# A change to a kernel

A Trainium2 kernel in Tile. Each change is traced through the code before it is run; then its result is given, and at the end why.

## The inputs

From the reference program:

~~~python
D_MODEL = 1024
BATCH = 1
SEQ = 512
DEPTH = 1
CHUNK = 64
D_MIX = D_MODEL
D_RNN = D_MIX // 2
RNN_BLOCKS = 8
RNN_BLOCK = D_RNN // RNN_BLOCKS
CONV_WIDTH = 4
RG_C = 8.0
N_HEADS = 8
HEAD_DIM = 64
D_ATTN = N_HEADS * HEAD_DIM
IDX_HEADS = 8
IDX_DIM = 64
TOPK_KEYS_MAX = 256
Q_BLOCK = 128
N_EXPERTS = 32
TOPK_EXPERTS = 4
D_FF = D_MODEL
SWIGLU_ALPHA = 1.702
SWIGLU_LIMIT = 7.0
MOE_BLOCK = 256
EPS = 1e-6
IN_SPLITS = [D_RNN, D_RNN, D_ATTN, D_ATTN, D_ATTN, IDX_HEADS * IDX_DIM, IDX_DIM, IDX_HEADS]
D_IN = sum(IN_SPLITS)
kernel_name = "hybrid_rglru_dsa_moe_adaln"
_drawn_inputs = setup_inputs
def setup_inputs(seed: int = 0) -> dict:
    key = jax.random.key(seed)
    ks = jax.random.split(key, 26)
    f32 = jnp.float32
    L = DEPTH
    def nrm(k, shape, scale):
        return jax.random.normal(k, shape, f32) * scale
    a_c = jax.random.uniform(ks[12], (L, D_RNN), f32, 0.81, 0.998)
    sig = a_c ** (1.0 / RG_C)
    return {
        "x": nrm(ks[0], (BATCH, SEQ, D_MODEL), 1.0),
        "c": nrm(ks[1], (BATCH, D_MODEL), 1.0),
        "w_ada": nrm(ks[2], (L, D_MODEL, 6 * D_MODEL), 0.5 * D_MODEL ** -0.5),
        "b_ada": nrm(ks[3], (L, 6 * D_MODEL), 0.02),
        "norm1_g": 1.0 + nrm(ks[4], (L, D_MODEL), 0.02),
        "w_in": nrm(ks[5], (L, D_MODEL, D_IN), D_MODEL ** -0.5),
        "conv_w": nrm(ks[6], (L, CONV_WIDTH, D_RNN), CONV_WIDTH ** -0.5),
        "conv_b": nrm(ks[7], (L, D_RNN), 0.02),
        "w_rg_a": nrm(ks[8], (L, RNN_BLOCKS, RNN_BLOCK, RNN_BLOCK), RNN_BLOCK ** -0.5),
        "b_rg_a": nrm(ks[9], (L, D_RNN), 0.02),
        "w_rg_x": nrm(ks[10], (L, RNN_BLOCKS, RNN_BLOCK, RNN_BLOCK), RNN_BLOCK ** -0.5),
        "b_rg_x": nrm(ks[11], (L, D_RNN), 0.02),
        "lru_lambda": jnp.log(sig) - jnp.log1p(-sig),
        "q_norm_g": 1.0 + nrm(ks[13], (L, HEAD_DIM), 0.02),
        "k_norm_g": 1.0 + nrm(ks[14], (L, HEAD_DIM), 0.02),
        "kidx_norm_g": 1.0 + nrm(ks[15], (L, IDX_DIM), 0.02),
        "rg_out_g": 1.0 + nrm(ks[16], (L, D_RNN), 0.02),
        "attn_out_g": 1.0 + nrm(ks[17], (L, D_ATTN), 0.02),
        "w_out": nrm(ks[18], (L, D_MIX, D_MODEL), D_MIX ** -0.5),
        "norm2_g": 1.0 + nrm(ks[19], (L, D_MODEL), 0.02),
        "w_router": nrm(ks[20], (L, D_MODEL, N_EXPERTS), D_MODEL ** -0.5),
        "b_router": nrm(ks[21], (L, N_EXPERTS), 0.01),
        "w1": nrm(ks[22], (L, N_EXPERTS, D_MODEL, 2 * D_FF), D_MODEL ** -0.5),
        "b1": nrm(ks[23], (L, N_EXPERTS, 2 * D_FF), 0.02),
        "w2": nrm(ks[24], (L, N_EXPERTS, D_FF, D_MODEL), D_FF ** -0.5),
        "b2": nrm(ks[25], (L, N_EXPERTS, D_MODEL), 0.02),
    }
def setup_inputs(seed=0):
    import zlib
    import numpy as np
    out = dict(_drawn_inputs(seed))
    spreads = {}
    factors = {'norm1_g': 3.487,
     'conv_b': 3.69,
     'b_rg_a': 8.0,
     'b_rg_x': 8.0,
     'q_norm_g': 8.0,
     'k_norm_g': 8.0,
     'kidx_norm_g': 4.812,
     'rg_out_g': 8.0,
     'attn_out_g': 8.0,
     'norm2_g': 3.954,
     'b_router': 7.618,
     'b1': 8.0,
     'b2': 43.744}
    for name, (base, spread) in spreads.items():
        noise = np.random.default_rng([zlib.crc32(name.encode()), seed]).standard_normal(out[name].shape)
        drawn = base * np.exp(spread * noise) if base else spread * noise
        out[name] = __import__('jax').numpy.asarray(drawn.astype(out[name].dtype))
    for name, factor in factors.items():
        out[name] = (out[name] * factor).astype(out[name].dtype)
    return out
~~~

## The kernel

This version passes the check below.

~~~python
from contextlib import ExitStack
import concourse.bass as bass
import concourse.tile as tile
from concourse import mybir
from concourse._compat import with_exitstack
F32 = mybir.dt.float32
F32R = mybir.dt.float32r
BF = mybir.dt.bfloat16
I32 = mybir.dt.int32
AF = mybir.ActivationFunctionType
OP = mybir.AluOpType
AX = mybir.AxisListType
PSUM = bass.MemoryType.PSUM
DRAM = bass.MemoryType.DRAM
S, D, H, HD, E, FF = 512, 1024, 8, 64, 32, 1024
NT = S // 128
KD = D // 128
EPS = 1e-6
NEG = -1.0e30
GONE = -3.0e38
LIMIT = 7.0
GLU_MAX = 6.9999532
CAP = 128
ARENA = 191
SLOT = 16
MAGIC = float(0x5F1FFFF9)
def at(ap, off, dims):
    return bass.AP(tensor=ap.tensor, offset=ap.offset + off, ap=dims)
@with_exitstack
def layer(ctx, tc, x, c, w_ada, b_ada, norm1_g, w_in, conv_w, conv_b, w_rg_a, b_rg_a, w_rg_x, b_rg_x,
          lru_lambda, q_norm_g, k_norm_g, kidx_norm_g, rg_out_g, attn_out_g, w_out, norm2_g,
          w_router, b_router, w1, b1, w2, b2, out, dbg=None):
    nc = tc.nc
    V, A, T, G = nc.vector, nc.scalar, nc.tensor, nc.gpsimd
    dbg = dbg or {}
    def dump(name, t):
        if name in dbg:
            nc.gpsimd.dma_start(dbg[name], t)
    const = ctx.enter_context(tc.tile_pool(name="const", bufs=1))
    dram = ctx.enter_context(tc.tile_pool(name="dram", bufs=1, space=DRAM))
    psp = ctx.enter_context(tc.tile_pool(name="psp", bufs=1, space=PSUM))
    base = (nc.sbuf_usable_end - ARENA * 1024) // 1024 * 1024
    views = {}
    h2_d = dram.tile([S, D], F32, name="h2_d")
    mod_d = dram.tile([4, D], F32, name="mod_d")
    out_rows = out[0]
    bk = [psp.tile([128, 512], F32, name=f"bank{i}") for i in range(8)]
    turn = {}
    def bank(*which):
        n = turn[which] = turn.get(which, -1) + 1
        return bk[which[n % len(which)]]
    def mem(kb, *shape, dt=F32):
        n = 1
        for d in shape:
            n *= d
        key = (kb, n, dt)
        if key not in views:
            assert kb * 1024 % 32 == 0 and kb * 1024 + n * (2 if dt == BF else 4) <= ARENA * 1024
            views[key] = nc.alloc_sbuf_tensor_at(f"mem{len(views)}", [128, n], dt, offset=base + int(kb * 1024)).ap()
        v = views[key]
        if len(shape) > 1:
            names = "abcd"[:len(shape)]
            v = v.rearrange(f"p ({' '.join(names)}) -> p {' '.join(names)}", **dict(zip(names, shape)))
        return v
    def pair(kb, blocks, n, per, src):
        step = per * n / 256
        raw = [mem(kb + step * j, per, n) for j in range(blocks // per)]
        for j, t in enumerate(raw):
            src(t, slice(j * per, j * per + per))
        return raw, [mem(kb + step * j, per, n, dt=F32R) for j in range(blocks // per)]
    R = [SLOT * i for i in range(7)]
    hh, hl = mem(R[5], KD, S, dt=F32R), mem(R[6], KD, S, dt=F32R)
    qiT = mem(R[3], H, S, dt=F32R)
    zq, zk = mem(R[3], NT, 512), mem(R[3] + 8, NT, 512)
    yR, yT = mem(R[4], 4, S), mem(R[4] + 8, 4, S)
    zv = mem(112, NT, 512)
    kiwi = mem(120, NT, HD + H)
    whi_at = (121.125, 131.375)
    wrt, cs32 = mem(139.375, KD, E), mem(140.375, KD, 32)
    xn = mem(141.625, NT, D)
    xr_gx = mem(141.625, 8, S + 3)
    xrp, gx = xr_gx[:, 0:4, :], xr_gx[:, 4:8, 0:S]
    kih, kil = mem(157.75, S, dt=F32R), mem(159.75, S, dt=F32R)
    score = [mem(161.75 + 2 * j, S) for j in range(2)]
    rls = [mem(165.75 + 2 * j, S) for j in range(2)]
    masks = mem(169.75, 1280)
    mask = [masks[:, 64 * i * (i + 1):64 * (i + 1) * (i + 2)] for i in range(NT)]
    kh = mem(141.625, H, S, dt=F32R)
    kl = mem(161.75, 4, S, dt=F32R)
    qT = mem(174.75, H, S, dt=F32R)
    Ps = [mem(121.125 + 2 * j, S) for j in range(4)]
    PTs = [mem(129.125 + 2 * j, 4, 128) for j in range(4)]
    part = mem(R[6], NT, D)
    g1r, A2r, sh2r, h2 = [mem(R[0] + 4 * j, D) for j in range(4)]
    sqB = mem(137.125, 4, 128)
    x2T = mem(157.75, KD, 128)
    jp = mem(187, 128, dt=I32)
    G.iota(jp, pattern=[[1, 128]], base=0, channel_multiplier=-1)
    ident = const.tile([128, 128], F32)
    V.tensor_scalar(ident, jp, 0.0, None, op0=OP.is_equal)
    later = const.tile([128, 128], BF)
    V.tensor_scalar(later, jp, 0.0, None, op0=OP.is_gt)
    onesb = const.tile([128, 128], BF)
    V.memset(onesb, 1.0)
    ones = const.tile([128, 1], F32)
    V.memset(ones, 1.0)
    slots = const.tile([128, 128], BF)
    G.iota(slots, pattern=[[1, 128]], base=0, channel_multiplier=0, allow_small_or_imprecise_dtypes=True)
    pcol = const.tile([128, 1], F32)
    G.iota(pcol, pattern=[[0, 1]], base=0, channel_multiplier=1, allow_small_or_imprecise_dtypes=True)
    fold = const.tile([128, E], F32)
    V.tensor_add(fold, ident[:, 0:32], ident[:, 32:64])
    V.tensor_add(fold, fold, ident[:, 64:96])
    V.tensor_add(fold, fold, ident[:, 96:128])
    g2r = const.tile([128, D], F32)
    def rstd_of(ss, n, name, t=None):
        if t is None:
            t = const.tile([128, 3, ss.shape[-1]], F32, name=name)
        v, y, q = t[:, 0], t[:, 1], t[:, 2]
        V.tensor_scalar(v, ss, 1.0 / n, EPS, op0=OP.mult, op1=OP.add)
        yi = y.bitcast(I32)
        V.tensor_scalar(yi, v.bitcast(I32), 1, None, op0=OP.logical_shift_right)
        V.tensor_scalar(yi, yi, -1.0, MAGIC, op0=OP.mult, op1=OP.add)
        for a, b in ((0.703952253, 0.703952253 * 2.38924456), (0.5, 1.5), (0.5, 1.5)):
            V.scalar_tensor_tensor(q, y, -a, v, op0=OP.mult, op1=OP.mult)
            V.tensor_mul(q, q, y)
            V.scalar_tensor_tensor(y, q, b, y, op0=OP.add, op1=OP.mult)
        return y
    def hilo(hi, lo, src, sub=None):
        A.copy(hi, src)
        (sub or V).tensor_sub(lo, src, hi)
    def mm3(p, ah, al, bh, bl, k, n):
        T.matmul(p, ah, bh, start=(k == 0), stop=False)
        T.matmul(p, al, bh, start=False, stop=False)
        T.matmul(p, ah, bl, start=False, stop=(k == n - 1))
    nc.sync.dma_start(xn, x[0].rearrange("(i p) d -> p i d", p=128))
    cc = const.tile([128, KD], F32)
    nc.scalar.dma_start(cc, at(c, 0, [[KD, 128], [1, KD]]))
    bcols = const.tile([128, 3, KD], F32)
    nc.scalar.dma_start(bcols[:, 0, :], at(b_ada, D, [[KD, 128], [1, KD]]))
    nc.scalar.dma_start(bcols[:, 1, :], at(b_ada, 0, [[KD, 128], [1, KD]]))
    nc.scalar.dma_start(bcols[:, 2, :], at(norm1_g, 0, [[KD, 128], [1, KD]]))
    wa_v = w_ada[0].rearrange("(p k) n -> p k n", k=KD)
    wi_v = w_in[0].rearrange("(p k) n -> p k n", k=KD)
    ada = [mem(R[3 + j], 4, D) for j in range(4)]
    def load_ada(v, k, n):
        t = ada[2 * (1 - v) + k // 4]
        nc.sync.dma_start(t[:, k % 4:k % 4 + n], wa_v[:, k:k + n, v * D:(v + 1) * D])
    load_ada(1, 0, 4)
    load_ada(1, 4, 4)
    load_ada(0, 0, 4)
    sv = mem(188, 128)[0:43]
    r0 = 0
    for src, n in ((conv_w, 16), (conv_b, 4), (b_rg_a, 4), (b_rg_x, 4), (lru_lambda, 4), (rg_out_g, 4), (attn_out_g, 4)):
        nc.scalar.dma_start(sv[r0:r0 + n, :], at(src, 0, [[128, n], [1, 128]]))
        r0 += n
    for src in (q_norm_g, k_norm_g, kidx_norm_g):
        nc.scalar.dma_start(sv[r0:r0 + 1, :], at(src, 0, [[0, 1], [0, 2], [1, 64]]))
        r0 += 1
    def load_vki(t, ks):
        nc.sync.dma_start(t[:, :, 0:256], wi_v[:, ks, 2304:2560])
        nc.sync.dma_start(t[:, :, 256:328], wi_v[:, ks, 3072:3144])
    def load_in(kb, c0, n=512):
        return pair(kb, KD, n, 2, lambda t, ks: nc.sync.dma_start(t, wi_v[:, ks, c0:c0 + n]))
    def part_of(t, a, b):
        return [v[:, :, a:b] for v in t[0]], [v[:, :, a:b] for v in t[1]]
    ss = const.tile([128, NT], F32)
    for i in range(NT):
        A.activation(mem(R[0] + 4 * i, D), xn[:, i, :], AF.Square, accum_out=ss[:, i:i + 1])
    w_vki = pair(R[2], KD, 328, 2, load_vki)
    for k in range(4, 8):
        load_ada(0, k, 1)
    w_qi = load_in(R[0], 2560)
    w_xr = load_in(R[1], 0)
    cs = const.tile([128, KD], F32)
    A.activation(cs, cc, AF.Tanh, scale=0.5)
    V.scalar_tensor_tensor(cs, cs, 1.0, cc, op0=OP.add, op1=OP.mult)
    V.tensor_scalar(cs32, cs[:, :, None].to_broadcast([128, KD, 32]), 0.5, None, op0=OP.mult)
    svt = const.tile([128, 43], F32)
    p0 = bank(7)
    T.transpose(p0[:, :43], sv, ident[:43, :43])
    V.tensor_copy(svt, p0[:, :43])
    V.tensor_scalar(svt[:, 20:28], svt[:, 20:28], 0.5, None, op0=OP.mult)
    cw = lambda j, b: svt[:, j * 4 + b:j * 4 + b + 1]
    cb = lambda b: svt[:, 16 + b:17 + b]
    bra = lambda b: svt[:, 20 + b:21 + b]
    brx = lambda b: svt[:, 24 + b:25 + b]
    grg = lambda b: svt[:, 32 + b:33 + b]
    gat = lambda b: svt[:, 36 + b:37 + b]
    gq, gk, gki = svt[:, 40:41], svt[:, 41:42], svt[:, 42:43]
    coef = const.tile([128, 4], F32)
    A.activation(coef, svt[:, 28:32], AF.Exp, scale=-1.0)
    A.activation(coef, coef, AF.Ln, bias=1.0)
    V.tensor_scalar(coef, coef, -4.0, None, op0=OP.mult)
    rs1 = rstd_of(ss, D, "rs1")
    for i in range(NT):
        V.tensor_scalar(xn[:, i, :], xn[:, i, :], rs1[:, i:i + 1], None, op0=OP.mult)
    pa = bank(6)
    for k in range(KD):
        for g in range(4):
            t = ada[2 * (g // 2) + k // 4][:, k % 4, :].rearrange("q (p j) -> q j p", j=KD)
            T.matmul(pa[32 * g:32 * g + 32, :], cs32[:, k, :], t[:, 4 * (g % 2):4 * (g % 2) + 4, :],
                     start=(k == 0), stop=(k == KD - 1))
    ada1 = mem(184.75, 512)
    V.tensor_copy(ada1, pa)
    pt = bank(7).rearrange("p (j m) -> p j m", j=4)
    for j in range(4):
        T.transpose(pt[:, j, :], ada1[:, j * 128:(j + 1) * 128], ident)
    A1 = const.tile([128, KD], F32)
    B1 = const.tile([128, KD], F32)
    for o, b, m in ((A1, 0, 0), (B1, 1, 64)):
        V.tensor_add(o.rearrange("p (g j) -> p g j", g=2), pt[:, :, m:m + 64:32].rearrange("p j g -> p g j"),
                     bcols[:, b, :].rearrange("p (g j) -> p g j", g=2))
    V.scalar_tensor_tensor(A1, A1, 1.0, bcols[:, 2, :], op0=OP.add, op1=OP.mult)
    for k in range(KD):
        p = bank(2, 3)
        for i in range(NT):
            T.transpose(p[:, i * 128:(i + 1) * 128], xn[:, i, k::KD], ident)
        h = mem(176.75 + 2 * (k % 4), S)
        V.tensor_scalar(h, p, A1[:, k:k + 1], B1[:, k:k + 1], op0=OP.mult, op1=OP.add)
        A.activation(hh[:, k, :], p, AF.Identity, scale=A1[:, k:k + 1], bias=B1[:, k:k + 1])
        (G if k % 2 else V).tensor_sub(hl[:, k, :], h, hh[:, k, :])
    npiece = [0]
    def split_in(raw, low, sub=None):
        npiece[0] += 1
        hi = mem(whi_at[(npiece[0] + 1) % 2], KD, raw[0].shape[2], dt=F32R)
        for q in range(4):
            hilo(hi[:, 2 * q:2 * q + 2], low[q], raw[q], sub)
        return hi, lambda k: low[k // 2][:, k % 2]
    def tok_piece(t, evac, sub=None):
        n = t[0][0].shape[2]
        hi, lo = split_in(*t, sub)
        for i in range(NT):
            p = bank(0, 1)
            sl = slice(i * 128, (i + 1) * 128)
            for k in range(KD):
                mm3(p[:, :n], hh[:, k, sl], hl[:, k, sl], hi[:, k, :], lo(k), k, KD)
            evac(i, p)
    def ch_piece(t, evac, b0, sub=None):
        hi, lo = split_in(*t, sub)
        for b in range(2):
            p = bank(0, 1)
            sl = slice(b * 128, (b + 1) * 128)
            for k in range(KD):
                mm3(p, hi[:, k, sl], lo(k)[:, sl], hh[:, k, :], hl[:, k, :], k, KD)
            evac(b0 + b, p)
    def halves(piece, t, evac, sub=None):
        for a in range(2):
            piece(part_of(t, 256 * a, 256 * a + 256), *evac(a), sub)
    def ev_vki(i, p):
        A.copy(zv[:, i, 256:512], p[:, 0:256])
        A.copy(kiwi[:, i, :], p[:, 256:328])
    def ev_tok(z, c0):
        return lambda i, p: A.copy(z[:, i, c0:c0 + 256], p[:, :256])
    def ev_qi(b, p):
        a, o = 2 * b, 2 * b + 1
        A.copy(qiT[0:64, a, :], p[0:64])
        V.tensor_sub(qiT[64:128, a, :], p[0:64], qiT[0:64, a, :])
        A.copy(qiT[64:128, o, :], p[64:128])
        V.tensor_sub(qiT[0:64, o, :], p[64:128], qiT[64:128, o, :])
    def ev_xr(b, p):
        A.copy(xrp[:, b, 3:], p)
    def ev_xg(b, p):
        A.activation(gx[:, b, :], p, AF.Gelu_apprx_tanh)
    hi, lo = split_in(*w_vki)
    ps = [bk[j] for j in (0, 1, 4, 5)]
    for k in range(KD):
        for i in range(NT):
            sl = slice(i * 128, (i + 1) * 128)
            mm3(ps[i][:, :328], hh[:, k, sl], hl[:, k, sl], hi[:, k, :], lo(k), k, KD)
    for i in range(NT):
        ev_vki(i, ps[i])
    halves(ch_piece, w_qi, lambda a: (ev_qi, 2 * a))
    ssk = const.tile([128, NT], F32)
    for i in range(NT):
        A.activation(rls[0][:, 0:HD], kiwi[:, i, 0:HD], AF.Square, accum_out=ssk[:, i:i + 1])
    rki = rstd_of(ssk, HD, "rki")
    p = bank(4, 5)
    for i in range(NT):
        kd = score[0].rearrange("p (i a d) -> p i a d", i=NT, a=2)[:, i]
        V.tensor_scalar(kd, kiwi[:, i, None, 0:HD].to_broadcast([128, 2, HD]), rki[:, i:i + 1], None, op0=OP.mult)
        T.transpose(p[:, i * 128:(i + 1) * 128], kd.rearrange("p a b -> p (a b)"), ident)
    A.activation(kih, p, AF.Copy, scale=gki)
    V.scalar_tensor_tensor(kil, p, gki, kih, op0=OP.mult, op1=OP.subtract)
    wis = const.tile([128, NT, H], F32)
    V.tensor_scalar(wis, kiwi[:, :, HD:], float(8 ** -0.5), None, op0=OP.mult)
    rl_n = [0]
    def scores(i):
        n = 128 * (i + 1)
        sc = score[i % 2]
        for h in range(H):
            p = bank(2, 3)
            q = qiT[:, h, i * 128:(i + 1) * 128]
            T.matmul(p[:, :n], q, kih[:, :n], start=True, stop=False)
            T.matmul(p[:, :n], q, kil[:, :n], start=False, stop=True)
            rl_n[0] += 1
            rl = rls[rl_n[0] % 2]
            A.activation(rl[:, :n], p[:, :n], AF.Relu, scale=float(HD ** -0.5))
            if h == 0:
                V.tensor_scalar(sc[:, :n], rl[:, :n], wis[:, i, 0:1], None, op0=OP.mult)
            else:
                V.scalar_tensor_tensor(sc[:, :n], rl[:, :n], wis[:, i, h:h + 1], sc[:, :n], op0=OP.mult, op1=OP.add)
        V.memset(sc[0:64, n - 64:n], NEG)
    m8s = [const.tile([128, 8], F32, name=f"m8{j}") for j in range(2)]
    def select(i):
        n = 128 * (i + 1)
        sc = score[i % 2]
        for r in range(16):
            m8 = m8s[r % 2]
            V.max(m8, sc[:, :n])
            V.match_replace(sc[:, :n], m8, sc[:, :n], GONE)
        V.tensor_scalar(mask[i], sc[:, :n], 0.5 * GONE, NEG, op0=OP.is_gt, op1=OP.mult)
    V.memset(mask[0], 0.0)
    V.memset(mask[0][0:64, 64:128], NEG)
    bd = mem(R[4] + 8, 2, 4, 128)
    def load_bd():
        G.memset(bd, 0.0)
        for g, w in enumerate((w_rg_a, w_rg_x)):
            for s in range(2):
                nc.scalar.dma_start(bd[s * 64:(s + 1) * 64, g, :, s * 64:(s + 1) * 64],
                                    w[0, s::2].rearrange("b i j -> i b j"))
    def rg_in(b):
        o = 174.75 + 8 * (b % 2)
        u, m, a2, ti = [mem(o + 2 * j, S) for j in range(4)]
        a = xrp[:, b, 3:]
        A.activation(u, xrp[:, b, 0:S], AF.Identity, scale=cw(0, b), bias=cb(b))
        for j in range(1, 4):
            V.scalar_tensor_tensor(u, xrp[:, b, j:j + S], cw(j, b), u, op0=OP.mult, op1=OP.add)
        for g, bias, t in ((0, bra(b), m), (1, brx(b), ti)):
            p = bank(7)
            T.matmul(p, bd[:, g, b, :], u, start=True, stop=True)
            A.activation(t, p, AF.Tanh, scale=0.5, bias=bias)
        A.activation(a, m, AF.Exp, scale=coef[:, b:b + 1], bias=coef[:, b:b + 1])
        A.activation(m, m, AF.Tanh, scale=coef[:, b:b + 1], bias=coef[:, b:b + 1])
        A.activation(a2, a, AF.Square)
        V.scalar_tensor_tensor(m, a2, 1.0, m, op0=OP.add, op1=OP.mult)
        V.scalar_tensor_tensor(u, ti, 1.0, u, op0=OP.add, op1=OP.mult)
    def rg_out(b):
        o = 174.75 + 8 * (b % 2)
        u, m = mem(o, S), mem(o + 2, S)
        G.tensor_mul(u, u, m)
        V.tensor_tensor_scan(m, xrp[:, b, 3:], u, 0.0, OP.mult, OP.add)
        V.tensor_mul(yR[:, b, :], gx[:, b, :], m)
    def rg(b0):
        for b in (b0, b0 + 1):
            rg_in(b)
        for b in (b0, b0 + 1):
            m = mem(174.75 + 8 * (b % 2) + 2, S)
            A.activation(m, m, AF.Sqrt, scale=-0.25)
        for b in (b0, b0 + 1):
            rg_out(b)
    scores(1)
    select(1)
    brt = const.tile([128, E], F32)
    nc.scalar.dma_start(brt, at(b_router, 0, [[0, 128], [1, E]]))
    nc.scalar.dma_start(wrt, w_router[0].rearrange("(p k) e -> p k e", k=KD))
    b1h = const.tile([128, FF], F32R)
    b1f = mem(174.75, FF)
    for q in range(2):
        for s in range(2):
            nc.scalar.dma_start(b1f[64 * q + 32 * s:64 * q + 32 * s + 32], b1[0, :, q * FF:(q + 1) * FF])
    b1o = b1f.rearrange("p (f two) -> p f two", two=2)[:, :, 1]
    V.tensor_scalar(b1o, b1o, 1.0, None, op0=OP.add)
    A.copy(b1h, b1f)
    for q in range(2):
        s = slice(64 * q + 32, 64 * q + 64)
        V.tensor_sub(b1h[s], b1f[s], b1h[s])
    G.memset(xrp[:, :, 0:3], 0.0)
    load_bd()
    w_xg = load_in(R[2], 512)
    halves(ch_piece, w_xr, lambda a: (ev_xr, 2 * a), G)
    scores(2)
    select(2)
    w_k = load_in(R[0], 1536)
    halves(ch_piece, w_xg, lambda a: (ev_xg, 2 * a), G)
    scores(3)
    select(3)
    dump("gx", gx)
    dump("xr", xrp)
    rg(0)
    rg(2)
    dump("yR", yR)
    w_q = load_in(R[1], 1024)
    halves(tok_piece, w_k, lambda a: (ev_tok(zk, 256 * a),), G)
    w_v = load_in(R[2], 2048, 256)
    halves(tok_piece, w_q, lambda a: (ev_tok(zq, 256 * a),), V)
    tok_piece(w_v, ev_tok(zv, 0), V)
    wo_v = w_out[0].rearrange("(b p) n -> p b n", p=128)
    wo = [pair(R[a], 4, D, 1, lambda t, bs, a=a: nc.sync.dma_start(t, wo_v[:, 4 * a + bs.start:4 * a + bs.stop]))
          for a in range(2)]
    def norm_heads(z, name, kb):
        sa = const.tile([128, NT * H], F32, name="sa" + name)
        for i in range(NT):
            sq = Ps[i].rearrange("p (h d) -> p h d", h=H)
            A.activation(sq, z[:, i].rearrange("p (h d) -> p h d", h=H), AF.Square)
            V.reduce_sum(sa[:, i * H:(i + 1) * H], sq, axis=AX.X)
        return rstd_of(sa, HD, name, mem(kb, 3, NT * H)).rearrange("p (i h) -> p i h", i=NT)
    def prep_k(pr, r):
        k2 = mem(R[4] + 8 + 4 * (pr % 2), NT, 2, 2, HD)
        for i in range(NT):
            z = zk[:, i, pr * 128:(pr + 1) * 128].rearrange("p (h d) -> p h d", h=2)
            (G if i == 3 else V).tensor_mul(k2[:, i], z[:, :, None, :].to_broadcast([128, 2, 2, HD]),
                         r[:, i, 2 * pr:2 * pr + 2, None, None].to_broadcast([128, 2, 2, HD]))
        for s in range(2):
            a = slice(64 * s, 64 * s + 64)
            p = bank(4, 5)
            for i in range(NT):
                T.transpose(p[:, i * 128:(i + 1) * 128], k2[:, i, s].rearrange("p a d -> p (a d)"), ident)
            A.activation(kh[:, 2 * pr + s, :], p, AF.Copy, scale=gk)
            V.scalar_tensor_tensor(kl[a, pr, :], p[a], gk[a], kh[a, 2 * pr + s, :], op0=OP.mult, op1=OP.subtract)
    def prep_q(pr):
        p = bank(4, 5)
        for i in range(NT):
            T.transpose(p[:, i * 128:(i + 1) * 128], zq[:, i, pr * 128:(pr + 1) * 128], ident)
        for s in range(2):
            a, b = slice(64 * s, 64 * s + 64), slice(64 - 64 * s, 128 - 64 * s)
            h = 2 * pr + s
            A.activation(qT[a, h, :], p[a], AF.Copy, scale=gq[a])
            V.scalar_tensor_tensor(qT[b, h, :], p[a], gq[a], qT[a, h, :], op0=OP.mult, op1=OP.subtract)
    rk = norm_heads(zk, "k", 157.75)
    for pr in range(4):
        prep_k(pr, rk)
    rq = norm_heads(zq, "q", 159.25)
    for i in range(NT):
        z = zq[:, i].rearrange("p (h d) -> p h d", h=H)
        (G if i == 3 else V).tensor_mul(z, z, rq[:, i, :, None].to_broadcast([128, H, HD]))
    for pr in range(4):
        prep_q(pr)
    natt = [0]
    def attend(i):
        n = 128 * (i + 1)
        ts = slice(i * 128, (i + 1) * 128)
        po = bank(6)
        for h in range(H):
            pr, s = h // 2, h % 2
            a = slice(64 * s, 64 * s + 64)
            p = bank(2, 3)
            T.matmul(p[:, :n], qT[:, h, ts], kh[:, h, :n], start=True, stop=False)
            T.matmul(p[:, :n], qT[a, h, ts], kl[a, pr, :n], start=False, stop=True)
            natt[0] += 1
            P, PT = Ps[natt[0] % 4], PTs[natt[0] % 4]
            st = const.tile([128, 3], F32, name="st", tag="st", bufs=4)
            V.tensor_tensor_reduce(P[:, :n], p[:, :n], mask[i], -float(HD ** -0.5), 3.0e38,
                                   OP.add, OP.min, st[:, 0:1])
            A.activation(P[:, :n], P[:, :n], AF.Exp, scale=-1.0, bias=st[:, 0:1], accum_out=st[:, 1:2])
            V.reciprocal(st[:, 2:3], st[:, 1:2])
            V.tensor_scalar(P[:, :n], P[:, :n], st[:, 2:3], None, op0=OP.mult)
            pp = bank(4, 5)
            for j in range(i + 1):
                T.transpose(pp[:, j * 128:(j + 1) * 128], P[:, j * 128:(j + 1) * 128], ident)
            A.copy(PT[:, 0:i + 1, :], pp[:, :n].rearrange("p (j q) -> p j q", j=i + 1))
            for j in range(i + 1):
                T.matmul(po[a, pr * 128:(pr + 1) * 128], zv[:, j, h * HD:(h + 1) * HD], PT[:, j, :],
                         start=(j == 0), stop=(j == i))
        A.copy(yT[:, :, ts], po.rearrange("p (r q) -> p r q", r=4))
    nld = [0]
    def modulate(st):
        va, vb = ((2, 4), (3, 5))[st]
        brow, rowf, n2row = [mem(R[5] + 10 + 2 * j, 512) for j in range(3)]
        for u, v in enumerate((va, vb)):
            nc.sync.dma_start(brow[64 * u:64 * u + 64, :], at(b_ada, v * D, [[512, 2], [0, 32], [1, 512]]))
        if st == 0:
            nc.sync.dma_start(n2row[64:128, :], at(norm2_g, 0, [[512, 2], [0, 32], [1, 512]]))
        p = bank(7)
        for k in range(KD):
            for g in range(4):
                v = (va, vb)[g // 2]
                nld[0] += 1
                t = mem(R[5] + 2 * (nld[0] % 5), 512)
                nc.sync.dma_start(t, wa_v[:, k, v * D + 512 * (g % 2):v * D + 512 * (g % 2) + 512])
                T.matmul(p[32 * g:32 * g + 32, :], cs32[:, k, :], t, start=(k == 0), stop=(k == KD - 1))
        V.tensor_add(rowf, p, brow)
        if st == 0:
            V.scalar_tensor_tensor(rowf[64:128, :], rowf[64:128, :], 1.0, n2row[64:128, :], op0=OP.add, op1=OP.mult)
        nc.sync.dma_start(mod_d[2 * st:2 * st + 2, :].rearrange("v (h n) -> (v h) n", h=2), rowf[0:128:32, :])
    def split_out(a, kb, g):
        raw, low = wo[a]
        hi = mem(kb, 4, D, dt=F32R)
        for b in range(4):
            A.activation(hi[:, b], raw[b][:, 0], AF.Copy, scale=g(b))
            V.scalar_tensor_tensor(low[b][:, 0], raw[b][:, 0], g(b), hi[:, b], op0=OP.mult, op1=OP.subtract)
        return hi, [v[:, 0] for v in low]
    def token_sums(p, sq, i):
        for b in range(4):
            T.matmul(p, sq[:, b, i * 128:(i + 1) * 128], ones, start=(b == 0), stop=(b == 3))
    ssA = const.tile([128, NT], F32)
    mh, ml = mem(R[3], 4, S, dt=F32R), mem(R[3] + 8, 4, S, dt=F32R)
    def rg_half():
        p = bank(7)
        sq = mem(R[6], 4, S)
        for b in range(4):
            A.activation(sq[:, b], yR[:, b], AF.Square)
        for i in range(NT):
            token_sums(p[:, i:i + 1], sq, i)
        V.tensor_copy(ssA, p[:, 0:NT])
        r = rstd_of(ssA, 512, "rA")
        for b in range(4):
            hilo(mh[:, b], ml[:, b], yR[:, b])
        wh, wl = split_out(0, R[2], grg)
        return r, wh, wl
    def rg_out_tile(i, r, wh, wl):
        for n in range(2):
            p = bank(0, 1)
            ns = slice(n * 512, (n + 1) * 512)
            for b in range(4):
                sl = slice(i * 128, (i + 1) * 128)
                mm3(p, mh[:, b, sl], ml[:, b, sl], wh[:, b, ns], wl[b][:, ns], b, 4)
            A.activation(part[:, i, ns], p, AF.Copy, scale=r[:, i:i + 1])
    def rows_of(st):
        for t, v in (((g1r, 0), (A2r, 1)), ((sh2r, 2), (g2r, 3)))[st]:
            nc.sync.dma_start(t, at(mod_d, v * D, [[0, 128], [1, D]]))
    def with_x(i):
        xt = mem(R[3] + 4 * (i % 2), D)
        nc.sync.dma_start(xt, x[0, i * 128:(i + 1) * 128, :])
        G.tensor_mul(part[:, i], part[:, i], g1r)
        G.tensor_add(part[:, i], part[:, i], xt)
    selb = const.tile([128, NT, E], BF)
    gts = const.tile([128, NT, E], F32)
    c0 = const.tile([128, E], F32)
    def router_weights():
        cols = const.tile([128, 2, KD], F32, name="cols2")
        for j in range(2):
            nc.sync.dma_start(cols[:, j, :], at(mod_d, (1 + j) * D, [[KD, 128], [1, KD]]))
        p = bank(7)
        for k in range(KD):
            T.matmul(p[:, :E], cols[:, 1, k:k + 1].to_broadcast([128, 128]), wrt[:, k, :], start=(k == 0), stop=(k == KD - 1))
        V.tensor_add(c0, p[:, :E], brt)
        V.tensor_mul(wrt, wrt, cols[:, 0, :, None].to_broadcast([128, KD, E]))
    def attn_out_tile(i, wh, wl):
        y = yT[:, :, i * 128:(i + 1) * 128]
        A.activation(sqB, y, AF.Square)
        p = bank(7)
        token_sums(p[:, 0:1], sqB, 0)
        r = rstd_of(p[:, 0:1], 512, f"rB{i}")
        bh, bl = [mem(R[4] + 4 * (i % 2) + 2 * j, 4, 128, dt=F32R) for j in range(2)]
        hilo(bh, bl, y)
        o = part[:, i]
        for n in range(2):
            p = bank(0, 1)
            ns = slice(n * 512, (n + 1) * 512)
            for b in range(4):
                mm3(p, bh[:, b], bl[:, b], wh[:, b, ns], wl[b][:, ns], b, 4)
            V.scalar_tensor_tensor(h2[:, ns], p, r, g1r[:, ns], op0=OP.mult, op1=OP.mult)
            V.tensor_add(o[:, ns], o[:, ns], h2[:, ns])
        for q in range(2):
            p = bank(4, 5)
            for k in range(4):
                T.transpose(p[:, k * 128:(k + 1) * 128], o[:, 4 * q + k::KD], ident)
            (A.copy if q else V.tensor_copy)(x2T[:, 4 * q:4 * q + 4, :], p.rearrange("p (k t) -> p k t", k=4))
        ss2 = const.tile([128, 1], F32, name=f"ss2_{i}")
        A.activation(h2, o, AF.Square, accum_out=ss2)
        p = bank(7)
        for k in range(KD):
            T.matmul(p[:, :E], x2T[:, k, :], wrt[:, k, :], start=(k == 0), stop=(k == KD - 1))
        r = rstd_of(ss2, D, f"r2{i}")
        lg = const.tile([128, E], F32, name="lgr", tag="lgr", bufs=2)
        V.scalar_tensor_tensor(lg, p[:, :E], r, c0, op0=OP.mult, op1=OP.add)
        if "logits" in dbg:
            nc.gpsimd.dma_start(dbg["logits"][i * 128:(i + 1) * 128, :], lg)
        m8 = const.tile([128, 8], F32, name="m8r", tag="m8r", bufs=2)
        V.max(m8, lg)
        st = const.tile([128, 8], F32, name="str", tag="str", bufs=2)
        V.tensor_scalar(st[:, 0:1], m8[:, 0:1], -1.0, None, op0=OP.mult)
        A.activation(st[:, 4:8], m8[:, 0:4], AF.Exp, bias=st[:, 0:1], accum_out=st[:, 1:2])
        V.memset(m8[:, 4:8], 3.0e38)
        mr = const.tile([128, E], F32, name="mr", tag="mr", bufs=2)
        V.match_replace(mr, m8, lg, GONE)
        V.tensor_scalar(selb[:, i, :], mr, 0.5 * GONE, None, op0=OP.is_lt)
        V.reciprocal(st[:, 2:3], st[:, 1:2])
        A.activation(lg, lg, AF.Exp, bias=st[:, 0:1])
        V.scalar_tensor_tensor(gts[:, i, :], lg, st[:, 2:3], selb[:, i, :], op0=OP.mult, op1=OP.mult)
        V.scalar_tensor_tensor(h2, o, r, A2r, op0=OP.mult, op1=OP.mult)
        V.tensor_add(h2, h2, sh2r)
        nc.sync.dma_start(h2_d[i * 128:(i + 1) * 128, :], h2)
    half_a = rg_half()
    attend(0)
    modulate(0)
    attend(1)
    modulate(1)
    router_weights()
    for i in range(NT):
        rg_out_tile(i, *half_a)
    rows_of(0)
    rows_of(1)
    half_b = split_out(1, R[5], gat)
    for i in range(NT):
        with_x(i)
    attend(2)
    attn_out_tile(0, *half_b)
    attn_out_tile(1, *half_b)
    attend(3)
    attn_out_tile(2, *half_b)
    attn_out_tile(3, *half_b)
    dump("yT", yT)
    pos = const.tile([128, NT, E], F32)
    pay = const.tile([128, NT, E, 5], BF)
    for i in range(NT):
        G.memset(pay[:, i, :, 0], float(i))
        G.tensor_copy(pay[:, i, :, 1], pcol.to_broadcast([128, E]))
    pp = bank(2, 3)
    for i in range(NT):
        for j in range(i):
            T.matmul(pp[:, i * E:(i + 1) * E], onesb, selb[:, j, :], start=(j == 0), stop=False)
        T.matmul(pp[:, i * E:(i + 1) * E], later, selb[:, i, :], start=(i == 0), stop=True)
    for j in range(NT):
        T.matmul(pp[:, NT * E:NT * E + E], onesb, selb[:, j, :], start=(j == 0), stop=(j == NT - 1))
    cnt = const.tile([128, E], F32)
    V.tensor_copy(cnt, pp[:, NT * E:NT * E + E])
    un = mem(142, NT, E)
    ps_ = mem(142.5, NT, E)
    V.tensor_copy(ps_, pp[:, :NT * E].rearrange("p (i e) -> p i e", i=NT))
    for i in range(NT):
        V.tensor_scalar(un[:, i, :], cnt, pcol, float(128 * i), op0=OP.add, op1=OP.add)
    V.tensor_sub(un, un, ps_)
    V.tensor_sub(ps_, ps_, un)
    V.tensor_mul(ps_, ps_, selb)
    V.tensor_add(pos, ps_, un)
    rem = mem(143, NT, E)
    V.tensor_copy(pay[:, :, :, 2], gts)
    V.tensor_sub(rem, gts, pay[:, :, :, 2])
    V.tensor_copy(pay[:, :, :, 3], rem)
    V.tensor_sub(rem, rem, pay[:, :, :, 3])
    V.tensor_copy(pay[:, :, :, 4], rem)
    dump("gts", gts)
    dump("pos", pos)
    idx_all = const.tile([128, E], I32)
    gate_all = const.tile([128, E], F32)
    xg = mem(112, D)
    ah, al = mem(116, KD, CAP, dt=F32R), mem(120, KD, CAP, dt=F32R)
    xhl = [(mem(124 + 8 * j, KD, CAP, dt=F32R), mem(128 + 8 * j, KD, CAP, dt=F32R)) for j in range(2)]
    act, lin = mem(140, FF), mem(144, FF)
    hib = [mem(148 + 8 * j, 2 * FF, dt=F32R) for j in range(4)]
    ys = [mem(183 + 4 * j, D) for j in range(2)]
    nhi = [0]
    nslot = [0]
    def hi_buf():
        nhi[0] += 1
        return hib[nhi[0] % 4]
    order = (2, 3, 1, 5, 4, 0, 6)
    def wslot(blocks, n, per, src):
        nslot[0] += 1
        return pair(R[order[(nslot[0] - 1) % 7]], blocks, n, per, lambda t, ks: nc.sync.dma_start(t, src(ks)))
    def route(e0, n, place=None, load=None):
        place = place or (lambda i, e: pos[:, i, e:e + 1])
        load = load or (lambda i, e: pay[:, i, e, :])
        p = bank(4, 5)
        for e in range(e0, e0 + n):
            oh = mem(181 + e % 2, NT, CAP, dt=BF)
            for i in range(NT):
                V.tensor_scalar(oh[:, i, :], slots, place(i, e), None, op0=OP.is_equal)
            for i in range(NT):
                T.matmul(p[:, (e - e0) * 8:(e - e0) * 8 + 5], oh[:, i, :], load(i, e),
                         start=(i == 0), stop=(i == NT - 1))
        v = const.tile([128, 8, 5], F32, name="rtv", tag="rtv", bufs=2)
        V.tensor_copy(v[:, :n], p[:, :8 * n].rearrange("p (n c) -> p n c", c=8)[:, :, 0:5])
        V.scalar_tensor_tensor(idx_all[:, e0:e0 + n], v[:, :n, 0], 128.0, v[:, :n, 1], op0=OP.mult, op1=OP.add)
        V.tensor_add(v[:, :n, 2], v[:, :n, 2], v[:, :n, 3])
        V.tensor_add(gate_all[:, e0:e0 + n], v[:, :n, 2], v[:, :n, 4])
    def gather(e):
        G.indirect_dma_start(out=xg, out_offset=None, in_=h2_d,
                             in_offset=bass.IndirectOffsetOnAxis(ap=idx_all[:, e:e + 1], axis=0))
    def turn_x(e):
        xh, xl = xhl[e % 2]
        for q in range(2):
            p = bank(4, 5).rearrange("p (k t) -> p k t", k=4)
            for k in range(4):
                T.transpose(p[:, k, :], xg[:, 4 * q + k::KD], ident)
            hilo(xh[:, 4 * q:4 * q + 4], xl[:, 4 * q:4 * q + 4], p)
    w1_v = w1[0].rearrange("e (p k) n -> e p k n", k=KD)
    w2_v = w2[0].rearrange("e (p k) n -> e p k n", k=KD)
    def pick(e, q, sel):
        V.tensor_add(sel, ident[:, 64 * q + e:64 * q + e + 1].to_broadcast([128, CAP]),
                     ident[:, 64 * q + 32 + e:64 * q + 33 + e].to_broadcast([128, CAP]))
    def up(e, pick=pick, src=lambda e: w1_v[e]):
        xh, xl = xhl[e % 2]
        pu = bk[0:4]
        for q in range(2):
            sel = mem(180 + 0.5 * q, CAP, dt=F32R)
            pick(e, q, sel)
            for n in range(2):
                T.matmul(pu[2 * q + n], sel, b1h[:, n * 512:(n + 1) * 512], start=True, stop=False)
        for q in range(4):
            raw, low = wslot(2, 2 * FF, 1, lambda ks: src(e)[:, 2 * q + ks.start:2 * q + ks.stop, :])
            for j in range(2):
                k = 2 * q + j
                hi, lo = hi_buf(), low[j][:, 0]
                A.copy(hi, raw[j][:, 0])
                if k in (2, 6):
                    G.tensor_sub(lo, raw[j][:, 0], hi)
                else:
                    V.tensor_sub(lo, raw[j][:, 0], hi)
                for n in range(4):
                    T.matmul(pu[n], xh[:, k, :], hi[:, n * 512:(n + 1) * 512], start=False, stop=False)
                for n in range(4):
                    T.matmul(pu[n], xl[:, k, :], hi[:, n * 512:(n + 1) * 512], start=False, stop=False)
                for n in range(4):
                    T.matmul(pu[n], xh[:, k, :], lo[:, n * 512:(n + 1) * 512], start=False, stop=(k == KD - 1))
        for n in range(4):
            u = pu[n].rearrange("p (f two) -> p f two", two=2)
            sl = slice(n * 256, (n + 1) * 256)
            A.activation(act[:, sl], u[:, :, 0], AF.Gelu_apprx_sigmoid)
            V.tensor_scalar(lin[:, sl], u[:, :, 1], LIMIT + 1.0, 1.0 - LIMIT, op0=OP.min, op1=OP.max)
        V.scalar_tensor_tensor(act, act, GLU_MAX, lin, op0=OP.min, op1=OP.mult)
    def turn_act(e):
        for q in range(2):
            p = bank(4, 5).rearrange("p (k t) -> p k t", k=4)
            for k in range(4):
                T.transpose(p[:, k, :], act[:, 4 * q + k::KD], ident)
            hilo(ah[:, 4 * q:4 * q + 4], al[:, 4 * q:4 * q + 4], p)
    def down(e, src=lambda e: w2_v[e]):
        py = bk[6:8]
        for q in range(2):
            raw, low = wslot(4, D, 2, lambda ks: src(e)[:, 4 * q + ks.start:4 * q + ks.stop, :])
            for j in range(2):
                r, lo = [v[j].rearrange("p m n -> p (m n)") for v in (raw, low)]
                hi = hi_buf()
                A.copy(hi, r)
                V.tensor_sub(lo, r, hi)
                for m in range(2):
                    k = 4 * q + 2 * j + m
                    sl = [slice(m * D + n * 512, m * D + (n + 1) * 512) for n in range(2)]
                    for n in range(2):
                        T.matmul(py[n], ah[:, k, :], hi[:, sl[n]], start=(k == 0), stop=False)
                    for n in range(2):
                        T.matmul(py[n], al[:, k, :], hi[:, sl[n]], start=False, stop=False)
                    for n in range(2):
                        T.matmul(py[n], ah[:, k, :], lo[:, sl[n]], start=False, stop=(k == KD - 1))
        y = ys[e % 2]
        for n in range(2):
            sl = slice(n * 512, (n + 1) * 512)
            A.activation(y[:, sl], py[n], AF.Copy, scale=gate_all[:, e:e + 1])
        G.tensor_mul(y, y, g2r)
        G.indirect_dma_start(out=out_rows, out_offset=bass.IndirectOffsetOnAxis(ap=idx_all[:, e:e + 1], axis=0),
                             in_=y, in_offset=None, compute_op=OP.add)
    route(0, 4)
    gather(0)
    turn_x(0)
    gather(1)
    b2t = mem(187, D)
    nc.scalar.dma_start(b2t[0:E], b2[0])
    for i in range(NT):
        p = bank(4, 5)
        T.transpose(p[:E, :128], gts[:, i, :], ident)
        gT = mem(144 + 0.5 * (i % 2), 128)[0:E]
        V.tensor_copy(gT, p[:E, :128])
        for n in range(2):
            q = bank(6, 7)
            T.matmul(q, gT, b2t[0:E, n * 512:(n + 1) * 512], start=True, stop=True)
            o = part[:, i, n * 512:(n + 1) * 512]
            tmp = mem(183 + 2 * n, 512)
            V.tensor_mul(tmp, q, g2r[:, n * 512:(n + 1) * 512])
            V.tensor_add(o, o, tmp)
        G.dma_start(out_rows[i * 128:(i + 1) * 128, :], part[:, i, :])
    for e in range(E):
        if e % 4 == 2 and e + 2 < E:
            route(e + 2, 4)
        up(e)
        if e + 1 < E:
            turn_x(e + 1)
        if e + 2 < E:
            gather(e + 2)
        if e:
            down(e - 1)
        turn_act(e)
    down(E - 1)
    nb = const.tile([128, E], F32)
    upto = const.tile([128, E], F32)
    wk = mem(112, E)
    ones_e = mem(112.25, E)
    V.memset(ones_e, 1.0)
    V.tensor_scalar(nb, cnt, float(CAP), None, op0=OP.is_gt)
    for j in range(2, S // CAP):
        V.tensor_scalar(wk, cnt, float(j * CAP), None, op0=OP.is_gt)
        V.tensor_add(nb, nb, wk)
    V.tensor_tensor_scan(upto, ones_e, nb, 0.0, OP.mult, OP.add)
    more = const.tile([128, 1], I32)
    V.tensor_copy(more, upto[:, E - 1:E])
    now = const.tile([128, 1], F32)
    V.memset(now, 0.0)
    half = const.tile([128, 2], F32)
    V.memset(half, 0.0)
    V.memset(half[0:64, 0:1], 1.0)
    V.memset(half[64:128, 1:2], 1.0)
    blocks = nc.values_load(more[0:1, 0:1], min_val=0, max_val=S * 4 // (CAP + 1))
    with tc.For_i(0, blocks, 1):
        col = const.tile([128, 4], F32)
        ei = const.tile([128, 1], I32)
        hot = mem(112.5, E)
        V.tensor_scalar(wk, upto, now, None, op0=OP.is_le)
        V.reduce_sum(col[:, 0:1], wk, axis=AX.X)
        V.tensor_mul(wk, wk, nb)
        V.reduce_sum(col[:, 1:2], wk, axis=AX.X)
        V.tensor_sub(col[:, 2:3], col[:, 1:2], now)
        V.tensor_scalar(col[:, 2:3], col[:, 2:3], -1.0, float(CAP), op0=OP.add, op1=OP.mult)
        V.tensor_scalar(now, now, 1.0, None, op0=OP.add)
        V.tensor_copy(ei, col[:, 0:1])
        V.tensor_scalar(hot, slots[:, 0:E], col[:, 0:1], None, op0=OP.is_equal)
        V.tensor_mul(wk, hot, fold)
        V.reduce_sum(col[:, 3:4], wk, axis=AX.X)
        posE = mem(113, NT)
        payE = mem(113.5, NT, 5, dt=BF)
        for i in range(NT):
            V.tensor_mul(wk, hot, pos[:, i, :])
            V.reduce_sum(posE[:, i:i + 1], wk, axis=AX.X)
            for m in range(5):
                V.tensor_mul(wk, hot, pay[:, i, :, m])
                V.reduce_sum(col[:, 1:2], wk, axis=AX.X)
                V.tensor_copy(payE[:, i, m:m + 1], col[:, 1:2])
        V.tensor_scalar(posE, posE, col[:, 2:3], None, op0=OP.add)
        ev = nc.values_load(ei[0:1, 0:1], engines=[mybir.EngineType.SP], min_val=0, max_val=E - 1)
        def pick_e(e, q, sel):
            V.tensor_scalar(col[:, 1:2], half[:, q:q + 1], col[:, 3:4], None, op0=OP.mult)
            V.tensor_copy(sel, col[:, 1:2].to_broadcast([128, CAP]))
        route(0, 1, lambda i, e: posE[:, i:i + 1], lambda i, e: payE[:, i, :])
        gather(0)
        turn_x(0)
        up(0, pick_e, lambda e: w1[0, bass.ds(ev, 1)].rearrange("e (p k) n -> p (e k) n", k=KD))
        turn_act(0)
        down(0, lambda e: w2[0, bass.ds(ev, 1)].rearrange("e (p k) n -> p (e k) n", k=KD))
_INS = ['x', 'c', 'w_ada', 'b_ada', 'norm1_g', 'w_in', 'conv_w', 'conv_b', 'w_rg_a', 'b_rg_a', 'w_rg_x', 'b_rg_x',
        'lru_lambda', 'q_norm_g', 'k_norm_g', 'kidx_norm_g', 'rg_out_g', 'attn_out_g', 'w_out', 'norm2_g',
        'w_router', 'b_router', 'w1', 'b1', 'w2', 'b2']
def kernel(**inputs):
    import numpy as np
    import concourse.bacc as bacc
    from concourse.bass_utils import run_bass_kernel_spmd
    nc = bacc.Bacc("TRN2", target_bir_lowering=False, num_devices=1)
    arrays, args = {}, []
    for name in _INS:
        a = np.ascontiguousarray(inputs[name])
        arrays[f"in_{name}_dram"] = a
        args.append(nc.dram_tensor(f"in_{name}_dram", a.shape, mybir.dt.from_np(a.dtype), kind="ExternalInput").ap())
    args.append(nc.dram_tensor("out_0_dram", (1, S, D), F32, kind="ExternalOutput").ap())
    with tile.TileContext(nc) as tc:
        layer(tc, *args)
    r = run_bass_kernel_spmd(nc, [arrays], core_ids=[0])
    return r.results[0]["out_0_dram"]
~~~

## The check

Each version is built for the chip and then run in the instruction-level simulator with its race detector on. The run must end, and the outputs must be finite and agree with the reference within bounds. A version can fail by a data race, a semaphore race, a deadlock, NaN or inf, wrong values, a read of memory that it has not written, or a refusal by the build. The simulator fills memory that was never written with NaN and refuses most reads of bytes that still belong to an earlier tile. Tile gives a tile its slot at its first write; tiles of one tag take their slots in the order in which the code first writes them, while other ready work may be reordered; a deadlock over slots is found when the kernel is built.

## Change 1, to the kernel above

~~~diff
--- before.py
+++ after.py
@@ -81,7 +81,7 @@
     xr_gx = mem(141.625, 8, S + 3)
     xrp, gx = xr_gx[:, 0:4, :], xr_gx[:, 4:8, 0:S]
     kih, kil = mem(157.75, S, dt=F32R), mem(159.75, S, dt=F32R)
-    score = [mem(161.75 + 2 * j, S) for j in range(2)]
+    kds = mem(161.75, S)
     rls = [mem(165.75 + 2 * j, S) for j in range(2)]
     masks = mem(169.75, 1280)
     mask = [masks[:, 64 * i * (i + 1):64 * (i + 1) * (i + 2)] for i in range(NT)]
@@ -277,7 +277,7 @@
     rki = rstd_of(ssk, HD, "rki")
     p = bank(4, 5)
     for i in range(NT):
-        kd = score[0].rearrange("p (i a d) -> p i a d", i=NT, a=2)[:, i]
+        kd = kds.rearrange("p (i a d) -> p i a d", i=NT, a=2)[:, i]
         V.tensor_scalar(kd, kiwi[:, i, None, 0:HD].to_broadcast([128, 2, HD]), rki[:, i:i + 1], None, op0=OP.mult)
         T.transpose(p[:, i * 128:(i + 1) * 128], kd.rearrange("p a b -> p (a b)"), ident)
     A.activation(kih, p, AF.Copy, scale=gki)
@@ -287,7 +287,7 @@
     rl_n = [0]
     def scores(i):
         n = 128 * (i + 1)
-        sc = score[i % 2]
+        sc = mask[i]
         for h in range(H):
             p = bank(2, 3)
             q = qiT[:, h, i * 128:(i + 1) * 128]
@@ -301,15 +301,13 @@
             else:
                 V.scalar_tensor_tensor(sc[:, :n], rl[:, :n], wis[:, i, h:h + 1], sc[:, :n], op0=OP.mult, op1=OP.add)
         V.memset(sc[0:64, n - 64:n], NEG)
-    m8s = [const.tile([128, 8], F32, name=f"m8{j}") for j in range(2)]
-    def select(i):
-        n = 128 * (i + 1)
-        sc = score[i % 2]
-        for r in range(16):
-            m8 = m8s[r % 2]
-            V.max(m8, sc[:, :n])
-            V.match_replace(sc[:, :n], m8, sc[:, :n], GONE)
-        V.tensor_scalar(mask[i], sc[:, :n], 0.5 * GONE, NEG, op0=OP.is_gt, op1=OP.mult)
+    m8s = [[const.tile([128, 8], F32, name=f"m8{i}{j}") for j in range(2)] for i in range(NT)]
+    def select(i, r):
+        sc, m8 = mask[i], m8s[i][r % 2]
+        V.max(m8, sc)
+        V.match_replace(sc, m8, sc, GONE)
+        if r == 15:
+            V.tensor_scalar(sc, sc, 0.5 * GONE, NEG, op0=OP.is_gt, op1=OP.mult)
     V.memset(mask[0], 0.0)
     V.memset(mask[0][0:64, 64:128], NEG)
     bd = mem(R[4] + 8, 2, 4, 128)
@@ -349,8 +347,11 @@
             A.activation(m, m, AF.Sqrt, scale=-0.25)
         for b in (b0, b0 + 1):
             rg_out(b)
-    scores(1)
-    select(1)
+    for i in range(1, NT):
+        scores(i)
+    for r in range(16):
+        for i in range(1, NT):
+            select(i, r)
     brt = const.tile([128, E], F32)
     nc.scalar.dma_start(brt, at(b_router, 0, [[0, 128], [1, E]]))
     nc.scalar.dma_start(wrt, w_router[0].rearrange("(p k) e -> p k e", k=KD))
@@ -369,12 +370,8 @@
     load_bd()
     w_xg = load_in(R[2], 512)
     halves(ch_piece, w_xr, lambda a: (ev_xr, 2 * a), G)
-    scores(2)
-    select(2)
     w_k = load_in(R[0], 1536)
     halves(ch_piece, w_xg, lambda a: (ev_xg, 2 * a), G)
-    scores(3)
-    select(3)
     dump("gx", gx)
     dump("xr", xrp)
     rg(0)
@@ -391,7 +388,7 @@
     def norm_heads(z, name, kb):
         sa = const.tile([128, NT * H], F32, name="sa" + name)
         for i in range(NT):
-            sq = Ps[i].rearrange("p (h d) -> p h d", h=H)
+            sq = rls[i % 2].rearrange("p (h d) -> p h d", h=H)
             A.activation(sq, z[:, i].rearrange("p (h d) -> p h d", h=H), AF.Square)
             V.reduce_sum(sa[:, i * H:(i + 1) * H], sq, axis=AX.X)
         return rstd_of(sa, HD, name, mem(kb, 3, NT * H)).rearrange("p (i h) -> p i h", i=NT)
@@ -444,7 +441,7 @@
                                    OP.add, OP.min, st[:, 0:1])
             A.activation(P[:, :n], P[:, :n], AF.Exp, scale=-1.0, bias=st[:, 0:1], accum_out=st[:, 1:2])
             V.reciprocal(st[:, 2:3], st[:, 1:2])
-            V.tensor_scalar(P[:, :n], P[:, :n], st[:, 2:3], None, op0=OP.mult)
+            (V if h % 2 else G).tensor_scalar(P[:, :n], P[:, :n], st[:, 2:3], None, op0=OP.mult)
             pp = bank(4, 5)
             for j in range(i + 1):
                 T.transpose(pp[:, j * 128:(j + 1) * 128], P[:, j * 128:(j + 1) * 128], ident)
@@ -572,10 +569,11 @@
         V.scalar_tensor_tensor(h2, o, r, A2r, op0=OP.mult, op1=OP.mult)
         V.tensor_add(h2, h2, sh2r)
         nc.sync.dma_start(h2_d[i * 128:(i + 1) * 128, :], h2)
+    attend(0)
     half_a = rg_half()
-    attend(0)
+    for i in range(1, NT):
+        attend(i)
     modulate(0)
-    attend(1)
     modulate(1)
     router_weights()
     for i in range(NT):
@@ -585,12 +583,8 @@
     half_b = split_out(1, R[5], gat)
     for i in range(NT):
         with_x(i)
-    attend(2)
-    attn_out_tile(0, *half_b)
-    attn_out_tile(1, *half_b)
-    attend(3)
-    attn_out_tile(2, *half_b)
-    attn_out_tile(3, *half_b)
+    for i in range(NT):
+        attn_out_tile(i, *half_b)
     dump("yT", yT)
     pos = const.tile([128, NT, E], F32)
     pay = const.tile([128, NT, E, 5], BF)
~~~

### Trace

1. The hunks, in order.
   - `score` (two 2 KiB buffers at 161.75 and 163.75) becomes a single `kds` at 161.75.
   - `kd` is built in `kds`.
   - `scores(i)` accumulates in `mask[i]` (region 169.75 to 174.75).
   - `m8s` becomes a 4 by 2 table of const tiles, and `select(i, r)` does one round in place on `mask[i]`.
   - All scores and selects move ahead of the `brt` load, with rounds interleaved over i = 1, 2, 3. The later calls go.
   - `norm_heads` puts its squares in `rls[i % 2]` (165.75, 167.75) instead of `Ps[i]` (121.125 onward).
   - In `attend`, the normalising multiply goes to GpSimd for even h.
   - `attend(0)` precedes `rg_half`. `attend(1..3)` precede `modulate(0)`, and `attn_out_tile` 0 to 3 run in one loop.

2. `kds`: the shape is S = 512 floats, viewed as (4, 2, 64), with block i at columns 128i. For i = 0 and i = 3 the columns are 0..127 and 384..511. These are the bytes and the view of the old `score[0]`. `V.tensor_scalar(kd, ...)` writes each block before its transpose. Closed.

3. `scores` into `mask[i]`: do the slices fit n? The bounds are 64·i·(i+1) to 64·(i+1)·(i+2).
   - i = 1: 128..384, 256 wide, n = 256.
   - i = 2: 384..768, 384 wide, n = 384.
   - i = 3: 768..1280, 512 wide, n = 512.

   They are disjoint. At h = 0, `V.tensor_scalar(sc[:, :n], rl[:, :n], wis...)` writes all n columns before any accumulate reads them. `V.memset(sc[0:64, n - 64:n], NEG)` stays inside the slice. `mask[0]` covers 0..127 and keeps its own two memsets.

4. Does anything live at 169.75 to 174.75 at that point? The temporaries `h` start at 176.75, `b1f` and the recurrent buffers at 174.75, and `xn` ends at 157.625. `rls` ends at 169.75, exactly where `masks` begins. Nothing else claims the region.

5. `select`: round r = 0 takes `m8s[i][0]`, `V.max` writes it, and `match_replace` reads it and rewrites `sc` in place, as the old code did on its buffer. Rounds 1 and 15 take `m8s[i][1]`. The 16 rounds remove 8 each, 128 keys in all, as before. At r = 15 the in-place compare turns values above 0.5·GONE into NEG and removed ones into 0. It is elementwise on the same addresses, so each element is read before it is replaced. The names m810 to m831 are distinct, and the i = 0 pair is never used. The added space is six tiles of 32 bytes. Closed.

6. Moving the scores early: `qiT` (48 to 64) is complete after `halves(ch_piece, w_qi, ...)`, and `kih`, `kil` and `wis` are written before the calls. `zk` and `zq` reuse 48 to 64 only later. Tile generates the waits on these overlaps. Banks 2 and 3 carry the score matmuls. Closed.

7. `norm_heads`: which bytes are live under `rls` at each call? `rls[0]` is 165.75 to 167.75 and `rls[1]` is 167.75 to 169.75. Another view covers them: `kl = mem(161.75, 4, S, dt=F32R)` is 8 KiB, 161.75 to 169.75, with `kl[:, pr]` at 161.75 + 2·pr. So `kl[:, 2]` has the address of `rls[0]` and `kl[:, 3]` that of `rls[1]`.

8. The first call, `norm_heads(zk, "k", 157.75)`, comes before any `kl` write. Its i = 0..3 use rls 0, 1, 0, 1, and each is reduced by `V.reduce_sum` into `sa`. The scores are finished with `rls`, so this call does no harm.

9. Then `for pr in range(4): prep_k(pr, rk)` runs. For pr = 0 it writes `kl[a, 0, :]` at 161.75. For pr = 2 and pr = 3, `V.scalar_tensor_tensor(kl[a, pr, :], p[a], gk[a], kh[...], ...)` with s = 0 and s = 1 fills all 128 partitions at 165.75 and 167.75 with the low parts of the keys.

10. Next comes `rq = norm_heads(zq, "q", 159.25)`. Is `kl` dead by then? `A.activation(sq, z[:, i]..., AF.Square)` writes 128 partitions by 512 floats:
    - i = 0 overwrites `kl[:, 2]`, i = 1 overwrites `kl[:, 3]`;
    - i = 2 overwrites `kl[:, 2]` again, i = 3 overwrites `kl[:, 3]` again.

    The final content is `zq[:, 2]` squared and `zq[:, 3]` squared. `attend` still reads it: `T.matmul(p[:, :n], qT[a, h, ts], kl[a, pr, :n], start=False, stop=True)`. No line rewrites `kl` in between, since `prep_q` writes only `qT`.

11. Size of the damage: for h = 4..7 (pr = 2, 3), the correct `kl` is the small rounding remainder of the keys. It is replaced by nonnegative squares of projected values, of order one or more. `qT` holds queries scaled by gains near 8, and 64 products are summed, so logits of those four heads move by far more than the original remainder. For h = 0..3, `kl[:, 0:2]` is intact. The old target `Ps[i]` at 121.125 to 129.125 does not touch `kl`.

12. Is this unordered or unwritten? Tile puts the square after the `prep_k` write and the attention matmul after the square, so the overlap is ordered. The bytes are written and finite. The softmax subtracts its row extremum through `st[:, 0:1]`, so the exponent stays at or below 0 and the sum is at least 1: no inf or NaN follows.

13. The GpSimd multiply: `P` and `st[:, 2:3]` are both in SBUF, so the operands are legal. The Trainium skill's PSUM page bars GpSimd only from PSUM. The scale is written by `V.reciprocal` on another engine, and Tile supplies that wait. The transpose into `pp` waits on it likewise.

14. The reordering: `attend(0)` and `rg_half` are disjoint. `attend` writes `yT` (72 to 80), while `rg_half` reads `yR` (64 to 72) and writes 48 to 64, 96 to 112 and 32 to 48. Does `zq` at 48 to 56 matter? `prep_q` is already traced. `modulate` uses 80 to 96 and bank 7, while `attend` uses banks 2 to 6. The output tiles write `bh`/`bl` at 64 to 72 after `yR` is consumed, `sqB` at 137.125 beyond `PTs`, and `x2T` at 157.75 to 161.75. All of `yT` is computed before the tile loop. Closed.

15. Weighing: the new in-place masks, the rounds and the reordering close. The second `norm_heads` call destroys the low key parts of heads 4 to 7 on every schedule, in an ordered and finite way. The attention output, and then the routing that depends on it, should be finite and far from the reference. The F32 write under an F32R view leaves a small chance of a build check speaking first, but no printed line shows one. The forecast is wrong values.

Verdict before the run: it gives wrong values (chance of passing: 3 in 100).

### Result

The version read memory that it had not written, or went out of bounds.

~~~text
RuntimeError: Attempt to read data for sbuf tensor mem20_93 (id: 26) accessed memory that's potentially conflicting with
  - mem16_89 (line 59, id: 22)
~~~

## Trying a fix

Step 10 found it. Counting `mem` keys, `mem20_93` is `kl` (id 26) and `mem16_89` is `rls[0]` (id 22). Their overlap is 165.75 to 167.75. The squares need scratch that misses `kl` on the second call; `Ps[i]` at 121.125 onward supplies it.

~~~diff
--- before.py
+++ after.py
@@ -389,5 +389,5 @@
         sa = const.tile([128, NT * H], F32, name="sa" + name)
         for i in range(NT):
-            sq = rls[i % 2].rearrange("p (h d) -> p h d", h=H)
+            sq = Ps[i].rearrange("p (h d) -> p h d", h=H)
             A.activation(sq, z[:, i].rearrange("p (h d) -> p h d", h=H), AF.Square)
             V.reduce_sum(sa[:, i * H:(i + 1) * H], sq, axis=AX.X)
~~~

Both `norm_heads` calls now square into 121.125 to 129.125, clear of `kl`, `kh`, `zq`, `zk` and `zv`, so `attend` reads the key parts that `prep_k` wrote. No space is added. In-place masks, interleaved rounds, the GpSimd multiply and the reordered attention remain. A second fault could hide behind the first in the later `attend` calls or output tiles, but their recounted regions are disjoint or dead before reuse. A pass is expected. Chance of passing: 93 in 100.

The patched version passed the check.

The run confirms that the refused read is gone and the outputs agree with the reference; the patched version was not run on a chip. The patch cures the fault: `kl` keeps its low key parts until `attend`. It gives up one hunk, `rls[i % 2]` as scratch, even for the k call, where `kl` is not yet written. The other hunks passed only together, and none is proven alone.

## Why change 1 failed

The rule that decides the case comes from the check and the message: most reads, as this tensor, of bytes last written under another tensor are refused. Before the change the squares went to `Ps[i]`, off `kl`. The first read to touch `kl[:, 2]` is at h = 4 in `attend(0)`, likely the one refused; the message names no instruction.

A chip would be harmed (not run): the low key parts of heads 4 to 7 are squares, so the scores are wrong.

The trace in hindsight. The cause was right and the class was wrong. Steps 7 to 10 found the exact overlap and the lost `kl` data. Step 12 then asked only whether the accesses were ordered and the bytes written: "The bytes are written and finite." It assumed that the matmul would be allowed to read them. The check as printed refuses most reads of bytes that still belong to an earlier tile. `rls[0]` and `kl` are separate `alloc_sbuf_tensor_at` tensors, because their keys `(kb, n, dt)` differ, so the read stops the run before any output is compared. Step 15 repeats the omission, expecting only a small chance of a build check.

Step 14 also misstates `rg_half`. Its `sq = mem(R[6], 4, S)` is 8 KiB, 96 to 104 and not 96 to 112. The step omits the low weight parts that `split_out(0, R[2], grg)` writes into the `wo[0]` slots at 0 to 16, and bank 7. None of this changes its finding, and the patched version passes with that order kept.

To carry over. When a scratch buffer is moved onto an address with several views, list every view of those bytes and check each call of the helper for data still to be read. If bytes last written under one tensor's name are then read under another's, this simulator refuses most such reads before values are compared.
